# A change to a kernel

A Trainium2 kernel in raw Bass. Each change is traced through the code before it is run; then its result is given, and at the end why.

## The inputs

From the reference program:

~~~python
D_MODEL = 1024
BATCH = 1
SEQ = 256
DEPTH = 2
HEAD_DIM = 64
MIX_WIDTH = D_MODEL
N_HEADS_A = (MIX_WIDTH // 2) // (2 * HEAD_DIM)
DV_A = 2 * HEAD_DIM
N_HEADS_B = (MIX_WIDTH // 2) // HEAD_DIM
DILATED_PATTERNS = ((128, 1), (512, 4), (2048, 16))
N_HEADS_C = (MIX_WIDTH // 2) // HEAD_DIM
MOBA_BLOCK = 256
MOBA_TOPK = 3
MOBA_Q_CHUNK = 16
N_HEADS_D = (MIX_WIDTH // 2) // HEAD_DIM
FORGET_BIAS_INIT = 4.0
Q_BLOCK = 128
NUM_BUCKETS = 32
MAX_DISTANCE = 128
N_BIAS_HEADS = max(N_HEADS_A + N_HEADS_B, N_HEADS_C)
D_FF = -(-8 * D_MODEL // (3 * 256)) * 256
LN_EPS = 1e-5
DEEPNORM_ALPHA = (2 * DEPTH) ** 0.25
DEEPNORM_BETA = (8 * DEPTH) ** -0.25
ATTN_SCALE = HEAD_DIM ** -0.5
AB_SIZES = [N_HEADS_A * 2 * HEAD_DIM, N_HEADS_A * 2 * HEAD_DIM, N_HEADS_A * DV_A,
            N_HEADS_B * HEAD_DIM, N_HEADS_B * HEAD_DIM, N_HEADS_B * HEAD_DIM]
CD_SIZES = [N_HEADS_C * HEAD_DIM] * 3 + [N_HEADS_D * HEAD_DIM] * 3 + [N_HEADS_D]
IN_AB = sum(AB_SIZES)
def setup_inputs(seed=0):
    out = dict(first_inputs(seed))
    for name, value in second_inputs(seed + 1).items():
        if name != "x":
            out[name + "_2"] = value
    return out
def setup_inputs(seed=0):
    import zlib
    import numpy as np
    out = dict(_drawn_inputs(seed))
    spreads = {}
    factors = {'b_ada': 2.987,
     'diff_subln_g': 8.0,
     'forget_b': 24.696,
     'ssd_conv_b_2': 3.359,
     's5_a_re_2': 64.0,
     's5_b_re_2': 2.892,
     's5_b_im_2': 2.887,
     's5_c_re_2': 2.883,
     's5_c_im_2': 2.886,
     's5_b_glu_2': 8.0,
     'attn_q_norm_2': 8.0,
     'attn_k_norm_2': 8.0,
     'attn_rel_bias_2': 8.0,
     'pool_scale_2': 3.12}
    for name, (base, spread) in spreads.items():
        noise = np.random.default_rng([zlib.crc32(name.encode()), seed]).standard_normal(out[name].shape)
        drawn = base * np.exp(spread * noise) if base else spread * noise
        out[name] = jnp.asarray(drawn.astype(out[name].dtype))
    for name, factor in factors.items():
        out[name] = (out[name] * factor).astype(out[name].dtype)
    return out
~~~

## The kernel

This version passes the check below. Parts that the changes do not touch are left out, as marked.

~~~python
from contextlib import ExitStack
import numpy as np
import concourse.bass as bass
from concourse import mybir
F32 = mybir.dt.float32
F32R = mybir.dt.float32r
BF16 = mybir.dt.bfloat16
ACT = mybir.ActivationFunctionType
ALU = mybir.AluOpType
AX = mybir.AxisListType
P = 128
T = 256
TT = T // P
D = 1024
KC = D // P
# ... lines 16 to 19 left out
RING = 3
# ... lines 21 to 26 left out
LAMBDA_INIT = 0.2
# ... lines 28 to 61 left out
    add = np.stack([causal] * 4 + [dilated] * 8 + [causal] * 8).astype(np.float32)
# ... lines 63 to 68 left out
def build_program(nc, a, out):
    ctx = ExitStack()
    with ctx:
# ... lines 72 to 75 left out
        bank = [ctx.enter_context(nc.psum_tensor(f"bank{i}", [P, 512], F32)) for i in range(8)]
# ... lines 77 to 79 left out
        x = sb("x", [P, TT, D])
        t32 = sb("t32", [P, KC, T])
        hH = sb("hH", [P, KC, T], F32R)
        hL = sb("hL", [P, KC, T], F32R)
        mix = sb("mix", [P, 10368])
# ... lines 85 to 88 left out
        ones = sb("ones", [P, P])
# ... lines 90 to 92 left out
        adaC = sb("adaC", [P, 2, 32])
# ... lines 94 to 96 left out
        silc = sb("silc", [P, KC])
        wsmall = sb("wsmall", [P, 2, KC, 8])
# ... lines 99 to 105 left out
        nat = t32[:].rearrange("p k t -> p (k t)").rearrange("p (a n) -> p a n", a=TT)
# ... lines 107 to 114 left out
        qT = carve(mix, 0, KC, T)
        kT = carve(mix, 2048, KC, T)
        v = carve(mix, 4096, TT, D)
# ... lines 118 to 122 left out
        act = carve(mix, 512, 512)
        gsc = carve(mix, 1024, 512)
# ... lines 125 to 136 stand in the diff
        proj_evac = sem("proj_evac")
        ada_step = [sem(f"ada_step{i}") for i in range(2)]
        ada_mm = [sem(f"ada_mm{i}") for i in range(2)]
        ada_out = [sem(f"ada_out{i}") for i in range(2)]
# ... lines 141 to 153 left out
        def ev(name):
            if name not in events:
                events[name] = sem("e_" + name)
            return events[name]
# ... lines 158 to 181 left out
        HEADS = {
            "ab": [(h, 64 * m, 128 * h, 128, h, 128 * h) for h in range(4) for m in range(2)]
# ... lines 184 to 188 left out
        HEAD0 = {"ab": 0, "cd": 16, "odd": 32}
        FLIPS = {"ab": 6, "cd": 4, "odd": 4}
        FLIP_BANK = {"ab": 0, "cd": 0, "odd": 4}
# ... lines 192 to 196 left out
        FLIP0 = {"ab": 0, "cd": 6, "odd": 10}
# ... lines 198 to 200 left out
        ones_col = ones[:, 0:1]
# ... lines 202 to 208 left out
        lam = carve(small, 64, 8)
# ... lines 210 to 213 left out
        neg_lam = small[:, 138:139]
# ... lines 215 to 379 left out
        def even_act(act_e, A, step, transposed, upper_part):
            for k in range(4):
                act_e.wait_ge(ev("conv_done"), k + 1)
                xs = xbcT[:, 2 * k:2 * k + 2, :]
                A(xs, xs, ACT.Silu).then_inc(ev("xbc_silu"), 1)
            A(zn, zn, ACT.Silu).then_inc(ev("z_silu"), 1)
# ... lines 386 to 424 left out
        def even_dve(dve, step, split_py, transposed, lower_part):
            TTn, TS, STT = dve.tensor_tensor, dve.tensor_scalar, dve.scalar_tensor_tensor
# ... lines 427 to 429 left out
            def dt_logs():
# ... lines 431 to 433 left out
                STT(sp8[0], sp8[1], -1.0, sp8[1], ALU.mult, ALU.min).then_inc(ev("dt_abs"), 1)
# ... lines 435 to 481 left out
            for s in range(9):
                if s < 8:
# ... lines 484 to 490 left out
                    STT(w[:, 2 * P:3 * P], upper[:], c1, bc[:, P:T], ALU.subtract, ALU.add).then_inc(ev("arg_done"), 1)
# ... lines 492 to 511 left out
            dve.sem_inc(ev("ssd_done"), 1)
            dve.wait_ge(ev("mag_in"), 1)
            step(dve.memset(magT[:, :, 0:1], 0.0))
            for h in range(2):
# ... lines 516 to 518 left out
                mag = magT.rearrange("p n c -> p (n c)")[:, 512 * h:512 * h + 512]
# ... lines 520 to 526 left out
                dve.tensor_tensor_scan(z[:, 0, :], mag, z[:, 0, :], 0.0, ALU.mult, ALU.add).then_inc(ev("s5_lo"), 1)
                step(dve.tensor_tensor_scan(z[:, 1, :], mag, z[:, 1, :], 0.0, ALU.mult, ALU.add))
                TTn(w[:, 0, :], z[:, 1, :], c5, ALU.mult)
                STT(w[:, 1, :], z[:, 1, :], -1.0, s5, ALU.mult, ALU.mult).then_inc(ev("s5_mine"), 1)
# ... lines 531 to 577 left out
        def odd_dve(dve, step, split_py, transposed, lower_part, attention):
            TTn, TS = dve.tensor_tensor, dve.tensor_scalar
# ... lines 580 to 583 left out
            def head_norm(i, z):
                dve.wait_ge(ev("qk_std"), i + 1)
                step(dve.reciprocal(hstat[:, i, :], hstd[:, i, :]))
# ... lines 587 to 605 left out
            for b in range(2):
                last = TS(kT[:, 2 * b:2 * b + 2, :], bank[2 + b][:].rearrange("p (c t) -> p c t", c=2),
# ... lines 608 to 612 left out
            dve.sem_inc(nat_ready, 2)
# ... lines 614 to 618 left out
        def pooling(pool, step):
# ... lines 620 to 626 left out
            for g, (w, z) in enumerate(zip(POOL_WINDOWS, pooled)):
                step(pool.tensor_scalar(z[:, 16:T], z[:, 16:T], 1.0 / w, None, ALU.mult))
                step(pool.tensor_tensor(z[:, 0:16], z[:, 0:16], poolc[:, 16 * g:16 * g + 16], ALU.mult))
                pool.tensor_tensor(z, z, uTo[:, g, :], ALU.subtract).then_inc(ev("pooled"), 1)
        block = ctx.enter_context(nc.Block())
        @block.sync
        def _(sp):
            def unit(slot, n, src):
                sp.wait_ge(lo_ready, n + (LO0 - RING + 1))
                sp.dma_start(raw[:, slot, :].rearrange("p (k c) -> p k c", k=src.shape[1]), src)\
                    .then_inc(raw_full[slot], 16)
            def qkv(name, w):
                n0 = START[name]
                with sp.Fori(0, 2) as m:
                    with sp.Fori(0, 2) as j:
# ... lines 642 to 649 left out
            def ffn(name):
# ... lines 651 to 659 left out
                with sp.Fori(1, FC - 1) as i:
                    body(i)
                tail = (col_unit(wg, g0 + FF - UC), col_unit(wu, u0 + FF - UC), row_unit(wd, FF - 2 * UC), row_unit(wd, FF - UC))
# ... lines 663 to 680 stand in the diff
            qkv("cd", a["w_in_cd"][0])
            straight("o_cd", [row_unit(o_w["o_cd"], UC * u) for u in range(4)])
# ... lines 683 to 691 left out
            sp.wait_ge(ev("x_final"), 2)
            sp.dma_start(out[0].rearrange("(a p) d -> p a d", p=P), x[:]).then_inc(out_done, 16)
            sp.wait_ge(out_done, 16)
        @block.gpsimd
        def _(pool):
# ... lines 697 to 699 left out
            def ada(l, slot, c0, used):
                pool.wait_ge(ada_step[slot], used)
                pool.dma_start(ada_b[0:1, slot, :], a["b_ada"][l:l + 1, bass.ds(c0, 512)]).then_inc(ada_full[slot], 16)
                pool.dma_start(ada_raw[:, slot, :].rearrange("p (k c) -> p k c", k=KC),
                               a["w_ada"][l][:, bass.ds(c0, 512)].rearrange("(k p) c -> p k c", p=P))\
                    .then_inc(ada_full[slot], 16)
# ... lines 706 to 720 left out
            load(wsmall[:, 1], a["even_w_in_2"][0][:, 1536:1544].rearrange("(k p) c -> p k c", p=P), ev("narrow_in"))
            pool.wait_ge(ev("toep_rows"), 2)
# ... lines 723 to 729 stand in the diff
            ada(0, 1, 3072, 16)
            ada(0, 0, 2560, 24)
            for c in range(1, 4):
                ada(0, 1, 3072 + 512 * c, 16 + 8 * c)
            def load_ln(l, n):
                pool.dma_start(lnv[:, 0, :], a["ln_g"][l, n:n + 1, :].to_broadcast([P, D])).then_inc(ln_loaded, 16)
                pool.dma_start(lnv[:, 1, :], a["ln_b"][l, n:n + 1, :].to_broadcast([P, D])).then_inc(ln_loaded, 16)
            for l in range(2):
                pool.wait_ge(nat_ready, 2 * TR[("o_ab", "o_cd")[l]] + 2)
                load_ln(l, 0)
                if l == 0:
                    pool.dma_start(bias[:, 0:8, :], toep_tile(12, 8)).then_inc(toep_in, 16)
                    ada(0, 0, 5120, 32)
                    with pool.Fori(0, 2) as m:
                        with pool.Fori(0, 4) as j:
                            ada(1, 1, m * 3072 + j * 512, (m * 4 + j) * 8 + 48)
                    ada(0, 0, 5632, 40)
                pool.wait_ge(ln_used, 2 * l + 1)
                load_ln(l, 1)
                if l == 0:
                    with pool.Fori(0, 2) as m:
                        with pool.Fori(0, 2) as j:
                            ada(1, 0, m * 3072 + j * 512 + 2048, (m * 2 + j) * 8 + 48)
# ... lines 753 to 763 left out
            def complex_mul(dst, u, w, tmp):
                step(pool.tensor_tensor(tmp[0], u[0], w[0], ALU.mult))
                step(pool.tensor_tensor(tmp[1], u[1], w[1], ALU.mult))
                step(pool.tensor_tensor(dst[0], tmp[0], tmp[1], ALU.subtract))
# ... lines 768 to 774 left out
            co, si, mag = s5c[:, 0, :], s5c[:, 1, :], s5c[:, 4, :]
            step(pool.tensor_tensor(power(1)[0], mag, co, ALU.mult))
            step(pool.tensor_tensor(power(1)[1], mag, si, ALU.mult))
# ... lines 778 to 780 left out
            step(pool.tensor_tensor(tmp16[0], mag, mag, ALU.mult))
# ... lines 782 to 785 left out
            complex_mul(at(2), (co, si), (co, si), tmp16)
# ... lines 787 to 800 left out
            for j in range(CHUNK):
                k = CHUNK - 1 - j
                pr, pi = (z.unsqueeze(2).to_broadcast([P, 16, 16]) for z in power(k)) if k else (None, None)
                for ri, (one, two, op) in enumerate(((bb[:, 0], bb[:, 1], ALU.subtract), (bb[:, 1], bb[:, 0], ALU.add))):
# ... lines 805 to 853 left out
        def _(act_e):
# ... lines 855 to 862 left out
            def split_py(n):
                split(n % RING, n, n // RING + 1)
            def ada_evac(slot, cnt, gdst=None, cdst=None, b=None):
                act_e.wait_ge(ada_mm[slot], cnt + 2)
                if gdst is not None:
                    A(gdst, bank[b or 7][:], ACT.Copy, bias=1.0).then_inc(ada_out[slot], 1)
                else:
                    A(cdst, bank[b or (0, 3)[slot]][:, 0:4], ACT.Copy).then_inc(ada_out[slot], 1)
            def upper_part(name, g):
# ... lines 872 to 875 left out
                A(hH[:, 2 * g:2 * g + 2, :], t32[:, 2 * g:2 * g + 2, :], ACT.Copy).then_inc(th_ready, 1)
            def transposed(name, scale=None, offset=0.0, groups=4, direct=False):
                for g in range(groups):
                    if not direct:
                        if g % 2 == 0:
                            act_e.wait_ge(tr_done, TRD[name] + g + 2)
                            for c in (2 * g + 2, 2 * g + 3):
                                last = A(t32[:, c, :], bank[TURN_BANK[name] + 1 + g][:, (c % 2) * T:(c % 2) * T + T], ACT.Identity,
                                         scale=scale(c), bias=offset(c) if offset else 0.0)
                            last.then_inc(t32_odd, 1)
                        upper_part(name, g)
                        continue
                    act_e.wait_ge(tr_done, TRD[name] + g + 1)
                    for c in (2 * g, 2 * g + 1):
                        last = A(hH[:, c, :], bank[4 + g][:, (c % 2) * T:(c % 2) * T + T], ACT.Copy,
                                 scale=scale(c) if scale else 1.0)
                    last.then_inc(th_ready, 1)
            def mixer(name, o, l):
# ... lines 894 to 926 left out
                def ada_done(slot, cnt, b):
                    if slot == 0:
                        half, m = (cnt - 2) % 2, (cnt - 2) // 2 % 2
# ... lines 930 to 1019 left out
            def ffn(name, with_ada=False):
# ... lines 1021 to 1024 left out
                def silu(i):
                    act_e.wait_ge(act_mul, i + f) if not (isinstance(i, int) and i + f == 0) else None
                    if name in RFFN:
                        act_e.wait_ge(g_scaled, i + (11 * RFFN[name] + 1))
                        A(sil, gsc, ACT.Silu).then_inc(sil_done, 1)
                    else:
                        A(sil, bank[4][:], ACT.Silu).then_inc(sil_done, 1)
# ... lines 1032 to 1051 left out
                if with_ada:
                    with act_e.Fori(0, 2) as m:
                        with act_e.Fori(0, 4) as j:
                            b = m * 4 + j
                            body(b + 1)
                            ada_evac(1, b + 6, cdst=adaC[:, 1, bass.ds(b * 4, 4)], b=7)
                if with_ada:
                    body(9)
                    ada_evac(0, 4, gdst=gate1[:, 1, 0:512], b=6)
# ... lines 1061 to 1066 left out
                if with_ada:
                    ada_evac(0, 5, gdst=gate1[:, 1, 512:1024], b=6)
# ... lines 1069 to 1087 left out
            def rms_turned(name, scale, direct, early=None):
                square(name, 0)
                split_py(START[name] + 1 if early is None else early)
# ... lines 1091 to 1094 left out
                act_e.wait_ge(row_mm, RMS[name] + 1)
                A(rowR[:], bank[ROW_BANK[name]][:, ROW_AT[name]:ROW_AT[name] + T], ACT.Copy).then_inc(row_ready, 1)
            def load(dst, src):
# ... lines 1098 to 1103 stand in the diff
                n = int(np.prod(src.shape)) // P
                load(rows[at:at + n, :], src.rearrange("a (k p) -> (a k) p", p=P))
            load(rows[C_S5D:C_S5D + 4, :], a["s5_d_2"][0].rearrange("(m g) i -> m (g i)", m=4))
# ... lines 1107 to 1109 left out
            load(rowC[0:16, :], a["s5_a_re_2"][0].rearrange("(n g) p -> n (g p)", g=2))
            load(rowC[16:32, :], a["s5_a_im_2"][0].rearrange("(n g) p -> n (g p)", g=2))
# ... lines 1112 to 1138 stand in the diff
                if l == 1:
                    transposed(p, joined(0, 1), joined(8, 1))
# ... lines 1141 to 1196 left out
        def _(dve):
            step = Chain(dve, v_step)
            TTn, TS, STT = dve.tensor_tensor, dve.tensor_scalar, dve.scalar_tensor_tensor
            def split(slot, n):
# ... lines 1201 to 1203 left out
                TTn(wL[:, slot, :], raw[:, slot, :], wH[:, slot, :].bitcast(F32), ALU.subtract).then_inc(lo_ready, 1)
            def split_py(n):
                split(n % RING, n)
# ... lines 1207 to 1221 stand in the diff
                    dve.wait_ge(ada_full[slot], cnt * 32 - 32)
                    dve.wait_ge(ada_mm[slot], cnt + 1)
                acc = ada_acc[:, slot, :]
                for k in range(lo, hi):
                    if k:
                        dve.wait_ge(ada_step[slot], cnt * 8 + k)
                    STT(acc, ada_raw[:, slot, 512 * k:512 * k + 512], silc[:, k:k + 1], ada_b[:, slot, :] if k == 0 else acc,
                        ALU.mult, ALU.add).then_inc(ada_step[slot], 1)
            def lower_part(r, g):
                dve.wait_ge(th_ready, 4 * r + g + 1)
                TTn(hL[:, 2 * g:2 * g + 2, :], t32[:, 2 * g:2 * g + 2, :], hH[:, 2 * g:2 * g + 2, :].bitcast(F32),
                    ALU.subtract).then_inc(tl_ready, 1)
            def transposed(name, scale=None, offset=None, whole=True, groups=4, direct=False):
                r, base = TR[name], TRD[name]
                if direct:
                    for g in range(groups):
                        dve.wait_ge(th_ready, 4 * r + g + 1)
                        for c in (2 * g, 2 * g + 1):
                            src, upper_c = bank[4 + g][:, (c % 2) * T:(c % 2) * T + T], hH[:, c, :].bitcast(F32)
                            if scale:
                                last = STT(hL[:, c, :], src, scale(c), upper_c, ALU.mult, ALU.subtract)
                            else:
                                last = TTn(hL[:, c, :], src, upper_c, ALU.subtract)
                        last.then_inc(tl_ready, 1)
                    return
                if whole:
                    dve.wait_ge(tr_done, base + groups)
                for g in range(groups):
                    if g % 2 and groups == 4:
                        lower_part(r, g - 1)
                        continue
                    dve.wait_ge(tr_done, base + g + 1)
                    for c in (2 * g, 2 * g + 1):
                        src, dst = bank[TURN_BANK[name] + g][:, (c % 2) * T:(c % 2) * T + T], t32[:, c, :]
                        sc = scale(c) if scale else None
                        if offset:
                            last = TS(dst, src, sc, offset(c), ALU.mult, ALU.add)
                        elif sc is not None:
                            last = TS(dst, src, sc, None, ALU.mult)
                        else:
                            last = dve.tensor_copy(dst, src)
                    last.then_inc(t32_ready, 1)
                    if g:
                        lower_part(r, g - 1)
                lower_part(r, groups - 1)
            def mixer(name, o, l):
                n0, g0, heads = START[name], HEAD0[name], HEADS[name]
                def maxima(i):
                    g, b = g0 + i, heads[i][4]
                    dve.wait_ge(s_ready, g + 1)
                    if b is None:
# ... lines 1273 to 1282 left out
                def normalise(i):
# ... lines 1284 to 1286 left out
                    step(dve.reciprocal(rs[:, g % 4, :], sums[:, g % 4, :]))
                    second = l == 0 and i < 8 and i % 2 == 1
                    if second:
                        step(TS(rs[:, g % 4, :], rs[:, g % 4, :], neg_lam, None, ALU.mult))
                        dve.wait_ge(o_done, g)
                    for tt in range(TT):
                        src, dst = bank[3][:, tt * dv:tt * dv + dv], nat[:, tt, oc:oc + dv]
                        r = rs[:, g % 4, tt:tt + 1]
                        if second:
                            last = STT(dst, src, r, dst, ALU.mult, ALU.add)
                        else:
                            last = TS(dst, src, r, None, ALU.mult)
# ... lines 1299 to 1311 left out
                else:
                    dve.wait_ge(ev("fd_mm"), 1)
                    step(TS(F8[1], bank[7][0:8, 0:T], a8[:, 0:1], -1.0, ALU.add, ALU.mult))
                    STT(F8[0], F8[1], -1.0, F8[1], ALU.mult, ALU.min).then_inc(ev("fd_abs"), 1)
# ... lines 1316 to 1326 left out
                    TTn(F8L[:, 128:384], F8[3], F8H[:, 128:384].bitcast(F32), ALU.subtract).then_inc(ev("forget_lo"), 1)
                dve.wait_ge(flip_out, FLIP0[name] + FLIPS[name])
                for it in range(1, 5):
                    for i in range(4):
# ... lines 1331 to 1360 left out
                        else:
                            if i == 0:
                                split_py(n0 + 14)
                            elif i == 2:
                                split_py(n0 + 15)
                                if l == 0:
                                    dve.wait_ge(ada_out[1], 7)
# ... lines 1368 to 1375 left out
                dve.sem_inc(nat_ready, 2)
                dve.wait_ge(ada_out[0], (5, 11)[l])
# ... lines 1378 to 1406 left out
            def ffn(name, with_ada=False):
                n0, f = START[name], 11 * FFN[name]
                by_row = rowR[:].unsqueeze(1).to_broadcast([P, 2, T])
                halves = lambda z: z.rearrange("p (a t) -> p a t", a=2)
                def scaled(i, n):
                    if name in RFFN:
                        dve.wait_ge(unit_used, n + (USED0 + 1))
                        TTn(halves(gsc), halves(bank[4][:]), by_row, ALU.mult).then_inc(g_scaled, 1)
                def product(i, n):
                    dve.wait_ge(unit_used, n + (USED0 + 1))
                    up = bank[5][:]
                    if name in RFFN:
                        TTn(halves(usc), halves(bank[5][:]), by_row, ALU.mult).then_inc(u_scaled, 1)
# ... lines 1420 to 1424 left out
                def hidden(i, n):
                    product(i, n)
                    TTn(aL[:], halves(act), aH[:].bitcast(F32), ALU.subtract).then_inc(act_lo, 1)
# ... lines 1428 to 1446 left out
                if with_ada:
                    ada(0, 4)
                    body(9)
                    ada(0, 5)
# ... lines 1451 to 1456 left out
                TTn(hL[:, 0:2, :], halves(act), hH[:, 0:2, :].bitcast(F32), ALU.subtract).then_inc(act_lo, 1)
# ... lines 1458 to 1463 left out
            def layer_norm(e, gate, y):
                def gated(tt, h):
                    y_in(tt, h, y)
                    at = slice(512 * h, 512 * h + 512)
                    return TTn(nat[:, tt, at], bank[SUM_BANK[y] + 2 * tt + h][:], gate1[:, gate, at], ALU.mult)
# ... lines 1469 to 1472 left out
                def normalise(tt):
                    dve.wait_ge(std_ready, 2 * e + tt + 1)
                    step(dve.reciprocal(rstd[:, tt:tt + 1], std[:, tt:tt + 1]))
                    TS(x[:, tt, :], x[:, tt, :], mv[:, tt, 0:1], rstd[:, tt:tt + 1], ALU.subtract, ALU.mult).then_inc(nat_ready, 1)
                gated(0, 0)
                step(gated(0, 1))
                step(STT(x[:, 0, :], x[:, 0, :], ALPHA, nat[:, 0, :], ALU.mult, ALU.add))
# ... lines 1480 to 1482 left out
                for h in range(2):
                    at = slice(512 * h, 512 * h + 512)
                    step(gated(1, h))
                    step(STT(x[:, 1, at], x[:, 1, at], ALPHA, nat[:, 1, at], ALU.mult, ALU.add))
# ... lines 1487 to 1492 left out
            def affine(e):
# ... lines 1494 to 1501 left out
                dve.sem_inc(ln_used, 1)
            def residual(add, y, last=False):
                for tt in range(TT):
                    for h in range(2):
                        y_in(tt, h, y)
                        xs = x[:, tt, 512 * h:512 * h + 512]
                        ins = STT(xs, bank[2 * tt + h][:], add, xs, ALU.mult, ALU.add)
# ... lines 1509 to 1511 left out
            def row_scale(name):
                for tt in range(TT):
                    dve.wait_ge(ssq_ready, 2 * RMS[name] + tt + 1)
                    step(dve.reciprocal(rstd[:, tt:tt + 1], std[:, tt:tt + 1]))
                    TS(diag[:, tt, :], ident[:], rstd[:, tt:tt + 1], None, ALU.mult).then_inc(diag_ready, 1)
            def rms_turned(name, scale, direct):
                transposed(name, scale, direct=direct, whole=False)
                split_py(START[name] + 1)
                row_scale(name)
                split_py(START[name] + 2)
# ... lines 1522 to 1539 stand in the diff
            step(dve.memset(toepE[:, 383:384], 0.0))
            dve.tensor_copy(toepE[:, 128:383], relrow[:, 255:0:-1]).then_inc(ev("toep_rows"), 1)
            dve.tensor_tensor_reduce(out=lamrow[:, 0:64], in0=lamrow[:, 0:64], in1=lamrow[:, 64:128], scale=1.0,
# ... lines 1543 to 1557 stand in the diff
            co, si, fr, fi, mag, t5, dt, th, r, sh, t10, t11 = (s5c[:, n, :] for n in range(12))
            dve.wait_ge(ev("s5_dt"), 1)
            step(TTn(th, dt, ai, ALU.mult))
            step(TS(t10, th, 1.0 / (2.0 * np.pi), ROUND_MAGIC, ALU.mult, ALU.add))
            step(TS(t10, t10, ROUND_MAGIC, None, ALU.subtract))
            step(STT(r, t10, -TWO_PI_PARTS[0], th, ALU.mult, ALU.add))
# ... lines 1564 to 1597 stand in the diff
                step(TTn(lnS[:, e, 0:8], lnC[:, 8 * e:8 * e + 8], sc, ALU.mult))
                step(TTn(lnS[:, e, 8:16], lnC[:, 32 + 8 * e:40 + 8 * e], sc, ALU.mult))
                step(TTn(lnS[:, e, 8:16], lnS[:, e, 8:16], sh, ALU.add))
# ... lines 1601 to 1603 left out
            def normed(e):
                name = LN_TR[e]
                transposed(name, lambda c: lnS[:, e, c:c + 1], lambda c: lnS[:, e, 8 + c:9 + c], whole=False)
# ... lines 1607 to 1611 left out
            for l, (p, o, f) in enumerate((("ab", "o_ab", "ff0"), ("cd", "o_cd", "ff1"))):
                if l == 1:
                    normed(1)
# ... lines 1615 to 1620 stand in the diff
                    dve.wait_ge(ada_out[1], 15)
                    join(1, 1, 0)
# ... lines 1623 to 1649 left out
        def _(pe):
            mm = pe.matmul
            def unit_in(slot, n):
                pe.wait_ge(lo_ready, n + (LO0 + 1))
                return (wH[:, slot, :].rearrange("p (k c) -> p k c", k=KC), wL[:, slot, :].rearrange("p (k c) -> p k c", k=KC))
            def cols_unit(slot, n, dst, name=None):
                H, L = unit_in(slot, n)
                for ft in range(2):
                    for k in range(KC):
# ... lines 1659 to 1661 left out
                        for i, (w, h) in enumerate(((wh, hH), (wh, hL), (wl, hH))):
                            last = mm(dst[:, ft * T:ft * T + T], w, h[:, k, :], start=(k == 0 and i == 0),
                                      stop=(k == KC - 1 and i == 2))
                last.then_inc(unit_used, 1)
            def toks_unit(slot, n, dst, name=None):
                H, L = unit_in(slot, n)
                for tt in range(TT):
                    for k in range(KC):
# ... lines 1670 to 1672 left out
                        for i, (h, w) in enumerate(((hh, H), (hh, L), (hl, H))):
                            last = mm(dst[:, tt * UC:tt * UC + UC], h, w[:, k, :], start=(k == 0 and i == 0),
                                      stop=(k == KC - 1 and i == 2))
                last.then_inc(unit_used, 1)
            def part(slot, n, dst, tokens, lo, hi, name=None):
                if lo == 0:
                    pe.wait_ge(lo_ready, n + (LO0 + 1))
                H, L = (w[:, slot, :].rearrange("p (k c) -> p k c", k=KC) for w in (wH, wL))
                for g in range(lo, hi):
                    half, k = g // KC, g % KC
                    at, out_c = slice(half * P, half * P + P), slice(half * T, half * T + T)
                    if name and half == 0 and k % 2 == 0:
# ... lines 1685 to 1689 left out
                    for i, (w, z) in enumerate(pairs):
                        last = mm(dst[:, out_c], w, z, start=(k == 0 and i == 0), stop=(k == KC - 1 and i == 2))
                if hi == 2 * KC:
# ... lines 1693 to 1709 left out
            def rows_last(n, first, second, ready=None):
# ... lines 1711 to 1717 left out
                rows_half(a_slot, *first, 1, False, False).then_inc(unit_used, 1)
                rows_half(b_slot, *second, 1, False, True).then_inc(unit_used, 1)
            def ada(l, slot, cnt, gate, b=None):
                pe.wait_ge(ada_step[slot], cnt * 8 + 8)
                pe.wait_ge(ada_out[slot], cnt + 1)
                acc = ada_acc[:, slot, :]
                if gate:
                    mm(bank[b or 7][:], ones[:], acc, start=True, stop=True).then_inc(ada_mm[slot], 1)
                else:
                    b = bank[b or (0 if slot == 0 else 3)]
                    for u in range(4):
                        last = mm(b[:, u:u + 1], acc[:, u * P:u * P + P], ones_col, start=True, stop=True)
                    last.then_inc(ada_mm[slot], 1)
            def transposed(name, src, chunks=KC):
                for tt in range(TT):
                    if tt and name in XPART:
                        pe.wait_ge(x_part, XPART[name] + 1)
                    else:
                        pe.wait_ge(nat_ready, 2 * TR[name] + tt + 1)
                    for k in range(chunks):
                        at = (k % 2) * T + tt * P
                        dst, piece = bank[TURN_BANK[name] + k // 2][:, at:at + P], src[:, tt, k * P:k * P + P]
                        if tt and k == 4 and name in XPART:
                            pe.wait_ge(nat_ready, 2 * TR[name] + 2)
                        last = pe.transpose(dst, piece, ident[:])
                        if tt and k % 2:
                            last.then_inc(tr_done, 1)
# ... lines 1745 to 1757 left out
            def mixer(name, o, l):
                n0, u0, g0, heads = START[name], PROJ[name], HEAD0[name], HEADS[name]
                def dense(it, lo, hi):
                    for u in range(3):
                        first, end = max(lo - 16 * u, 0), min(hi - 16 * u, 16)
# ... lines 1763 to 1774 left out
                def scores(i):
# ... lines 1776 to 1787 left out
                    mm(sc[:, 128:384], q[:, P:T], k, start=(b is not None), stop=True, skip_group_check=True).then_inc(s_ready, 1)
# ... lines 1789 to 1843 left out
                for it in range(1, 5):
                    for i in range(4):
# ... lines 1846 to 1853 left out
                        if it < 4:
                            dense(it, 12 * i, 12 * i + 12)
                            if l == 0 and (it, i) == (1, 0):
                                pe.wait_ge(ada_out[0], 4)
# ... lines 1858 to 1864 left out
                        else:
                            if i == 0:
                                pe.wait_ge(proj_evac, u0 + 12 + EVAC0)
                            if i == 1:
                                pe.wait_ge(ada_out[1 - l], (7, 10)[l])
# ... lines 1870 to 1932 left out
            def ffn(name, with_ada=False):
# ... lines 1934 to 1953 left out
                if with_ada:
                    body(9)
                    ada(0, 0, 4, True, 6)
# ... lines 1957 to 1963 left out
                if with_ada:
                    ada(0, 0, 5, True, 6)
                rows_last(n0 + 31, (aH, aL, 0), (hH, hL, 0), ready=FC + f)
            def ada_late(b):
                pe.wait_ge(ada_step[1], b * 8 + 56)
                pe.wait_ge(ada_out[1], b + 7)
                for u in range(4):
                    last = mm(bank[7][:, u:u + 1], ada_acc[:, 1, u * P:u * P + P], ones_col, start=True, stop=True)
                last.then_inc(ada_mm[1], 1)
            pe.wait_ge(ev("first_in"), 32)
# ... lines 1974 to 1980 stand in the diff
            pe.wait_ge(ev("dt_rows"), 1)
# ... lines 1982 to 1992 stand in the diff
                if l == 1:
                    transposed(p, x)
# ... lines 1995 to 2025 left out
_SHAPE = (1, T, D)
# ... lines 2027 to 2039 left out
~~~

## The check

Each version is built for the chip and then run in the instruction-level simulator with its race detector on. The run must end, and the outputs must be finite and agree with the reference within bounds. A version can fail by a data race, a semaphore race, a deadlock, NaN or inf, wrong values, a read of memory that it has not written, or a refusal by the build. The simulator fills memory that was never written with NaN and refuses most reads of bytes that still belong to an earlier tile.

## Change 1, to the kernel above

~~~diff
--- before.py
+++ after.py
@@ -125,12 +125,14 @@
         usc = carve(mix, 1536, 512)
         ada_raw = carve(late, 0, 2, KC * 512)
         ada_acc = carve(late, 8192, 2, 512)
-        first_raw = [z.rearrange("p (k c) -> p k c", k=KC) for z in
-                     (ada_raw[:, 0, :], ada_raw[:, 1, :], mix[:, 0:KC * 512], ada_raw[:, 0, :])]
+        first_raw = [[z.rearrange("p (k c) -> p k c", c=512) for z in halves] for halves in
+                     ((ada_raw[:, 0, 0:2048], ada_raw[:, 0, 2048:4096]), (ada_raw[:, 1, 0:2048], ada_raw[:, 1, 2048:4096]),
+                      (mix[:, 0:2048], mix[:, 2048:4096]), (t32[:].rearrange("p k t -> p (k t)"), mix[:, 4096:6144]))]
         lnv = carve(mix, 1024, 2, D)
         PT = carve(late, 4096, 2, 384)
         gate1 = sb("gate1", [P, 2, D])
         ada_b = carve(late, 9216, 2, 512)
+        first_b = gate1[:].rearrange("p a (b c) -> p (a b) c", c=512)
         raw_full = [sem(f"raw_full{i}") for i in range(RING)]
         ada_full = [sem(f"ada_full{i}") for i in range(2)]
         hi_ready, lo_ready, unit_used = sem("hi_ready"), sem("lo_ready"), sem("unit_used")
@@ -663,18 +665,19 @@
                 for u, src in enumerate(tail):
                     n = n0 + 29 + u
                     unit(n % RING, n, src)
-            def first_ada(b, reused):
-                if reused:
-                    sp.wait_ge(ada_step[b % 2], 8)
-                sp.dma_start(ada_b[0:1, b % 2, :], a["b_ada"][0:1, 512 * b:512 * b + 512]).then_inc(ev(f"ada_in{b}"), 16)
-                sp.dma_start(first_raw[b], a["w_ada"][0][:, 512 * b:512 * b + 512].rearrange("(k p) c -> p k c", p=P))\
-                    .then_inc(ev(f"ada_in{b}"), 16)
-            sp.wait_ge(ev("ada_b_zero"), 1)
-            first_ada(0, False)
-            first_ada(1, False)
+            def first_ada(b):
+                for half in range(2):
+                    at = KC // 2 * half
+                    src = a["w_ada"][0][P * at:P * at + D // 2, 512 * b:512 * b + 512]
+                    sp.dma_start(first_raw[b][half], src.rearrange("(k p) c -> p k c", p=P))\
+                        .then_inc(ev(f"ada_in{b}{half}"), 16)
+            first_ada(0)
+            sp.wait_ge(ev("first_b_zero"), 1)
+            sp.dma_start(first_b[0:1].rearrange("p a c -> p (a c)"), a["b_ada"][0:1, 0:2048]).then_inc(ev("first_b"), 16)
+            first_ada(1)
             sp.dma_start(x[:], a["x"][0].rearrange("(a p) d -> p a d", p=P)).then_inc(ev("x_in"), 16)
-            first_ada(2, True)
-            first_ada(3, True)
+            first_ada(2)
+            first_ada(3)
             qkv("ab", a["w_in_ab"][0])
             straight("o_ab", [row_unit(o_w["o_ab"], UC * u) for u in range(4)])
             ffn("ff0")
@@ -723,7 +726,7 @@
             pool.dma_start(toep.ap()[0:20, :], toepA).then_inc(toep_out, 16)
             pool.dma_start(toep.ap()[20:28, :], toepE).then_inc(toep_out, 16)
             pool.wait_ge(toep_out, 32)
-            pool.wait_ge(ev("cols_ready"), 2)
+            pool.wait_ge(ev("cols_tr"), 1)
             pool.dma_start(bias[:, 0:12, :], toep_tile(0, 12)).then_inc(toep_in, 16)
             pool.wait_ge(ada_step[1], 16)
             ada(0, 0, 2048, 16)
@@ -1098,6 +1101,8 @@
                 act_e.dma_start(dst, src).then_inc(ev("rows_in"), 16)
             act_e.dma_start(ident[:], a["k_ident"]).then_inc(ev("first_in"), 16)
             act_e.dma_start(rows_c, a["c"].rearrange("o (k p) -> (o k) p", p=P)).then_inc(ev("first_in"), 16)
+            act_e.wait_ge(ev("c_cols"), 1)
+            A(silc[:], bank[0][:, 0:8], ACT.Silu).then_inc(ev("silc"), 1)
             for at, src in ((C_FF1, a["ffn1_norm_2"]), (C_MIX, a["mix_norm_2"]), (C_FF2, a["ffn2_norm_2"]),
                             (C_CONVB, a["ssd_conv_b_2"]), (C_CONVW, a["ssd_conv_w_2"][0]), (C_SSDN, a["ssd_norm_2"]),
                             (C_GLUB, a["s5_b_glu_2"]), (C_PSCALE, a["pool_scale_2"]), (C_SUBLN, a["diff_subln_g"])):
@@ -1112,27 +1117,26 @@
             load(rowL[0:32, :], a["ln_g"].rearrange("l n (k p) -> (l n k) p", p=P))
             load(rowL[32:64, :], a["ln_b"].rearrange("l n (k p) -> (l n k) p", p=P))
             load(dt2, a["s5_log_dt_2"][0].rearrange("(n g) -> n g", g=2))
-            act_e.wait_ge(ev("c_cols"), 1)
-            A(silc[:], bank[0][:, 0:8], ACT.Silu).then_inc(ev("silc"), 1)
             def first_ada(b):
                 ada_evac(b % 2, b // 2, cdst=adaC[:, 0, 4 * b:4 * b + 4])
             first_ada(0)
             first_ada(1)
             act_e.wait_ge(ev("lam_sums"), 1)
             A(lam[0:1, 2:4], lam[0:1, 0:2], ACT.Exp).then_inc(ev("lam_exp"), 1)
+            first_ada(2)
+            split_py(0)
+            first_ada(3)
+            act_e.wait_ge(ev("scale_ready"), 1)
+            transposed("ab", lambda c: adaC[:, 0, 8 + c:9 + c], lambda c: adaC[:, 0, c:c + 1])
+            split_py(1)
+            split_py(2)
             act_e.wait_ge(ev("cols_ready"), 2)
             step(A(s5c[:, 6, :], colC[:, 32:48], ACT.Exp))
             A(small[0:8, 175:176], a8[:, 2:3], ACT.Exp).then_inc(ev("s5_dt"), 1)
             act_e.wait_ge(ev("s5_angle"), 1)
             step(A(s5c[:, 4, :], s5c[:, 7, :], ACT.Exp))
-            first_ada(2)
             A(s5c[:, 9, :], s5c[:, 8, :], ACT.Sin, scale=0.5).then_inc(ev("s5_sin"), 1)
             A(s5c[:, 1, :], s5c[:, 8, :], ACT.Sin).then_inc(ev("s5_sin"), 1)
-            first_ada(3)
-            act_e.wait_ge(ev("scale_ready"), 1)
-            transposed("ab", lambda c: adaC[:, 0, 8 + c:9 + c], lambda c: adaC[:, 0, c:c + 1])
-            for n in range(RING):
-                split_py(n)
             e = 0
             for l, (p, o, f) in enumerate((("ab", "o_ab", "ff0"), ("cd", "o_cd", "ff1"))):
                 joined = lambda at, e: (lambda c: lnS[:, e, at + c:at + c + 1])
@@ -1207,15 +1211,16 @@
             def ada(slot, cnt, first=None):
                 if first is None:
                     dve.wait_ge(ada_full[slot], cnt * 32 - 32)
-                else:
-                    dve.wait_ge(ev(f"ada_in{first}"), 32)
                 dve.wait_ge(ada_mm[slot], cnt + 1)
                 acc = ada_acc[:, slot, :]
+                rows_b = ada_b[:, slot, :] if first is None else first_b[:, first, :]
                 for k in range(KC):
-                    src = ada_raw[:, slot, 512 * k:512 * k + 512] if first is None else first_raw[first][:, k, :]
+                    if first is not None and k % (KC // 2) == 0:
+                        dve.wait_ge(ev(f"ada_in{first}{2 * k // KC}"), 16)
+                    src = ada_raw[:, slot, 512 * k:512 * k + 512] if first is None else first_raw[first][2 * k // KC][:, k % (KC // 2), :]
                     if k:
                         dve.wait_ge(ada_step[slot], cnt * 8 + k)
-                    STT(acc, src, silc[:, k:k + 1], ada_b[:, slot, :] if k == 0 else acc, ALU.mult, ALU.add)\
+                    STT(acc, src, silc[:, k:k + 1], rows_b if k == 0 else acc, ALU.mult, ALU.add)\
                         .then_inc(ada_step[slot], 1)
             def ada_some(slot, cnt, lo, hi):
                 if lo == 0:
@@ -1522,18 +1527,20 @@
             for s, k in ((lo_ready, LO0), (unit_used, USED0), (proj_evac, EVAC0), (nat_ready, 2), (ada_mm[0], 1),
                          (ada_mm[1], 1), (ada_out[0], 1), (ada_out[1], 1)):
                 dve.sem_inc(s, k)
-            dve.memset(ada_b[:], 0.0).then_inc(ev("ada_b_zero"), 1)
             dve.memset(ones[:], 1.0)
+            dve.memset(first_b[:], 0.0).then_inc(ev("first_b_zero"), 1)
+            dve.memset(ada_b[:], 0.0)
             dve.memset(eps_ln, LN_EPS)
             dve.memset(eps_rms, RMS_EPS)
             dve.memset(zeros[:], 0.0).then_inc(ev("consts"), 1)
             dve.wait_ge(ev("silc"), 1)
+            dve.wait_ge(ev("first_b"), 16)
             ada(0, 0, 0)
-            ada(1, 0, 1)
             dve.wait_ge(setup_in, 16 * SETUP_LOADS)
             dve.wait_ge(ev("rows_in"), 16 * ROW_LOADS)
             dve.tensor_copy(rowC[32:48, :].rearrange("n (g p) -> n g p", g=2), dt2.unsqueeze(2).to_broadcast([16, 2, HD]))\
                 .then_inc(ev("dt_rows"), 1)
+            ada(1, 0, 1)
             dve.wait_ge(ev("toep_mm"), 1)
             TTn(toepA, bank[1][0:20, 0:TOEP], addc, ALU.add).then_inc(ev("toep_rows"), 1)
             dve.tensor_copy(toepE[:, 0:128], relrow[:, 256:257].to_broadcast([8, 128]))
@@ -1543,15 +1550,25 @@
                                      scalar=0.0, op0=ALU.mult, op1=ALU.add, accum_out=lam[0:1, 0:1])
             dve.tensor_tensor_reduce(out=lamrow[:, 128:192], in0=lamrow[:, 128:192], in1=lamrow[:, 192:256], scale=1.0,
                                      scalar=0.0, op0=ALU.mult, op1=ALU.add, accum_out=lam[0:1, 1:2]).then_inc(ev("lam_sums"), 1)
+            ada(0, 1, 2)
+            dve.wait_ge(ev("lam_exp"), 1)
+            step(TTn(lam[0:1, 4:5], lam[0:1, 3:4], lam[0:1, 2:3], ALU.subtract))
+            TS(lam[0:1, 5:6], lam[0:1, 4:5], -LAMBDA_INIT, None, ALU.add).then_inc(ev("lam_row"), 1)
+            ada(1, 1, 3)
             dve.wait_ge(ev("cols_tr"), 1)
             dve.tensor_copy(lnC[:], bank[2][:, 176:240])
             dve.tensor_copy(colC[:], bank[2][:, 128:176]).then_inc(ev("cols_ready"), 1)
             step(dve.tensor_copy(cols[:], bank[2][:, 0:NCOL]))
             TS(cols[:, C_SUBLN:C_SUBLN + 1], cols[:, C_SUBLN:C_SUBLN + 1], 1.0 - LAMBDA_INIT, None, ALU.mult)
             TS(cols[:, C_QN:C_QN + 1], cols[:, C_QN:C_QN + 1], ATTN_SCALE, None, ALU.mult).then_inc(ev("cols_ready"), 1)
-            dve.wait_ge(ev("lam_exp"), 1)
-            step(TTn(lam[0:1, 4:5], lam[0:1, 3:4], lam[0:1, 2:3], ALU.subtract))
-            TS(lam[0:1, 5:6], lam[0:1, 4:5], -LAMBDA_INIT, None, ALU.add).then_inc(ev("lam_row"), 1)
+            split_py(0)
+            dve.wait_ge(ada_out[0], 3)
+            dve.wait_ge(ada_out[1], 3)
+            step(TS(adaC[:, 0, 8:16], adaC[:, 0, 8:16], 1.0, None, ALU.add))
+            dve.sem_inc(ev("scale_ready"), 1)
+            transposed("ab", lambda c: adaC[:, 0, 8 + c:9 + c], lambda c: adaC[:, 0, c:c + 1], whole=False)
+            split_py(1)
+            split_py(2)
             dve.wait_ge(ev("lam_col"), 1)
             dve.tensor_copy(neg_lam, bank[2][:, 256:257])
             ar, ai = colC[:, 0:16], colC[:, 16:32]
@@ -1564,34 +1581,27 @@
             step(STT(r, t10, -TWO_PI_PARTS[1], r, ALU.mult, ALU.add))
             step(STT(r, t10, -TWO_PI_PARTS[2], r, ALU.mult, ALU.add))
             step(TS(r, r, 3.1415925, -3.1415925, ALU.min, ALU.max))
-            TTn(th, dt, ar, ALU.mult).then_inc(ev("s5_angle"), 1)
-            ada(0, 1, 2)
-            ada(1, 1, 3)
-            dve.wait_ge(ada_out[0], 3)
-            dve.wait_ge(ada_out[1], 3)
-            step(TS(adaC[:, 0, 8:16], adaC[:, 0, 8:16], 1.0, None, ALU.add))
-            dve.sem_inc(ev("scale_ready"), 1)
-            transposed("ab", lambda c: adaC[:, 0, 8 + c:9 + c], lambda c: adaC[:, 0, c:c + 1], whole=False)
-            for n in range(RING):
-                split_py(n)
-            dve.wait_ge(ev("s5_sin"), 2)
-            step(TTn(t10, sh, sh, ALU.mult))
-            step(TS(co, t10, -2.0, 1.0, ALU.mult, ALU.add))
-            step(TTn(t10, mag, co, ALU.mult))
-            step(TS(t10, t10, -1.0, None, ALU.add))
-            step(TTn(t11, mag, si, ALU.mult))
-            step(TTn(th, ar, ar, ALU.mult))
-            step(TTn(r, ai, ai, ALU.mult))
-            step(TTn(th, th, r, ALU.add))
-            step(dve.reciprocal(t5, th))
-            step(TTn(th, t10, ar, ALU.mult))
-            step(TTn(r, t11, ai, ALU.mult))
-            step(TTn(th, th, r, ALU.add))
-            step(TTn(fr, th, t5, ALU.mult))
-            step(TTn(th, t11, ar, ALU.mult))
-            step(TTn(r, t10, ai, ALU.mult))
-            step(TTn(th, th, r, ALU.subtract))
-            step(TTn(fi, th, t5, ALU.mult))
+            step(TTn(th, dt, ar, ALU.mult))
+            dve.sem_inc(ev("s5_angle"), 1)
+            def s5_factors():
+                dve.wait_ge(ev("s5_sin"), 2)
+                step(TTn(t10, sh, sh, ALU.mult))
+                step(TS(co, t10, -2.0, 1.0, ALU.mult, ALU.add))
+                step(TTn(t10, mag, co, ALU.mult))
+                step(TS(t10, t10, -1.0, None, ALU.add))
+                step(TTn(t11, mag, si, ALU.mult))
+                step(TTn(th, ar, ar, ALU.mult))
+                step(TTn(r, ai, ai, ALU.mult))
+                step(TTn(th, th, r, ALU.add))
+                step(dve.reciprocal(t5, th))
+                step(TTn(th, t10, ar, ALU.mult))
+                step(TTn(r, t11, ai, ALU.mult))
+                step(TTn(th, th, r, ALU.add))
+                step(TTn(fr, th, t5, ALU.mult))
+                step(TTn(th, t11, ar, ALU.mult))
+                step(TTn(r, t10, ai, ALU.mult))
+                step(TTn(th, th, r, ALU.subtract))
+                step(TTn(fi, th, t5, ALU.mult))
             def join(e, l, at):
                 sh, sc = adaC[:, l, at:at + 8], adaC[:, l, at + 8:at + 16]
                 step(TS(sc, sc, 1.0, None, ALU.add))
@@ -1615,6 +1625,8 @@
                 mixer(p, o, l)
                 layer_norm(e, 0, o)
                 normed(e)
+                if l == 0:
+                    s5_factors()
                 ffn(f, with_ada=(l == 0))
                 if l == 0:
                     dve.wait_ge(ada_out[0], 7)
@@ -1974,7 +1986,6 @@
             pe.transpose(bank[0][:, 0:8], rows_c, ident[0:8, 0:8]).then_inc(ev("c_cols"), 1)
             pe.wait_ge(ev("consts"), 1)
             ada(0, 0, 0, False)
-            ada(0, 1, 0, False)
             pe.wait_ge(setup_in, 16 * SETUP_LOADS)
             pe.wait_ge(ev("rows_in"), 16 * ROW_LOADS)
             mm(bank[1][0:20, 0:TOEP], table, onehot, start=True, stop=True).then_inc(ev("toep_mm"), 1)
@@ -1982,11 +1993,12 @@
             pe.transpose(bank[2][:, 0:NCOL], rows, ident[0:NCOL, 0:NCOL])
             pe.transpose(bank[2][:, 176:240], rowL, ident[0:64, 0:64])
             pe.transpose(bank[2][:, 128:176], rowC, ident[0:48, 0:48]).then_inc(ev("cols_tr"), 1)
+            ada(0, 1, 0, False)
+            pe.wait_ge(ev("x_in"), 16)
+            transposed("ab", x)
+            ada(0, 0, 1, False)
             pe.wait_ge(ev("lam_row"), 1)
             mm(bank[2][:, 256:257], ones[0:1, :], lam[0:1, 5:6], start=True, stop=True).then_inc(ev("lam_col"), 1)
-            ada(0, 0, 1, False)
-            pe.wait_ge(ev("x_in"), 16)
-            transposed("ab", x)
             ada(0, 1, 1, False)
             pe.wait_ge(ada_out[0], 3)
             for l, (p, o, f) in enumerate((("ab", "o_ab", "ff0"), ("cd", "o_cd", "ff1"))):
~~~

### Trace

1. The diff in order.
 - Carves: `first_raw` becomes four pairs of 2048-column halves. Block 3 moves from `ada_raw` slot 0 to `t32` plus `mix[:, 4096:6144]`. `first_b` views `gate1` as [P, 4, 512].
 - SP: two DMAs per block on `ada_in{b}{half}`, one bias DMA on `first_b`; the waits on `ada_b_zero` and `ada_step` go.
 - Pool: `cols_ready` >= 2 becomes `cols_tr` >= 1 before `bias[:, 0:12, :]` is loaded.
 - ACT: `silc` moves ahead of most row loads; `first_ada(2)`, `first_ada(3)`, the "ab" turn and the splits move ahead of the S5 exponentials.
 - DVE `ada`: waits per half, bias from `first_b`.
 - DVE setup: memsets reordered, `ada(1, 0, 1)` after `dt_rows`, the `lam_row` block before the `cols_tr` block, the turn before the S5 angle, S5 factors deferred to layer 0.
 - PE: `ada(0, 1, 0)` after `cols_tr`; the "ab" transposes and `ada(0, 0, 1)` before the lambda matmul into `bank[2][:, 256:257]`.

2. Shapes of the halves. `ada_raw[:, 0, 0:2048]` with c=512 gives k=4. `t32` is 8·256 = 2048 floats, also k=4. In SP, half 1 has at=4, rows 512 to 1023, and "(k p)" with p=128 gives k=4. In DVE, `2 * k // KC` is 0 for k=0..3 and 1 for k=4..7, with `k % 4` inside. The wait is taken at k=0 and k=4, for 16, the full count of one DMA. All four blocks fit.

3. Is `first_b` written before it is read? `first_b` is memset on all partitions, then `first_b_zero`; SP waits for that, writes row 0 with 2048 values, and DVE waits `first_b` >= 16 before `ada(0, 0, 0)`. The memset is ordered before the read through that chain. The printed writes of `gate1` by ACT come later, in `ada_evac` with `gdst`. Matching names and counts close it.

4. Could `t32` be overwritten while block 3 is still read? DVE reads it in `ada(1, 1, 3)` at k=0..3. DVE first writes `t32` in `transposed("ab")`, after `ada_out[1]` >= 3, which follows the matmul that waited on `ada_step[1]` >= 16. ACT's odd groups wait for `scale_ready`, later still. Closed. Whether staging rows share `t32` or `mix[:, 0:6144]` depends on carves left out.

5. Do the ada counts close without a cycle?
 - DVE `ada(0,0,0)` brings `ada_step[0]` to 8; PE waits 8 and `ada_out[0]` >= 1, the seed; `ada_mm[0]` becomes 2 and ACT's `first_ada(0)` passes.
 - PE's `ada(0,1,0)` follows `cols_tr`, which needs `dt_rows`; DVE gives that before `ada(1,0,1)`. Then `ada_step[1]` = 8 and `ada_mm[1]` = 2.
 - DVE `ada(0,1,2)` waits `ada_mm[0]` >= 2, met. PE transposes after `x_in`, then `ada(0,0,1)` on 16.
 - ACT gives `lam_exp` after `lam_sums` and before `first_ada(2)`; DVE's `lam_row` follows, PE's lambda matmul, then `ada(0,1,1)`.
 - DVE's `split_py(0)` follows ACT's, which stands before `first_ada(3)`. `scale_ready` then releases ACT.
 - `cols_ready` is 2 before ACT's S5 wait, and `s5_dt`, `s5_angle`, `s5_sin` follow in turn. No cycle appears.

6. Does the earlier turn collide with a PSUM bank of `ada`? Turns take four banks from `TURN_BANK["ab"]`, whose value is left out. The old order put `ada(0, 1, 1)` into bank 3 after the turn and before its evacuation, so "ab" could not have included bank 3; a span of four that avoids bank 3 among eight is banks 4 to 7. `ada` uses 0 and 3. The turn is clear of them.

7. What now orders the lambda matmul against readers of bank 2? PE writes `bank[2][:, 0:NCOL]`, `[:, 176:240]`, `[:, 128:176]`, then gives `cols_tr`. DVE reads those with `dve.tensor_copy(lnC[:], bank[2][:, 176:240])`, `colC` and `cols`. Formerly these copies preceded `TS(lam[0:1, 5:6], ...).then_inc(ev("lam_row"), 1)` on DVE, and the increment on the later instruction held PE off. Now the DVE order is: `ada(0, 1, 2)`, `lam_exp`, `lam_row`, `ada(1, 1, 3)`, `cols_tr`, and only then the three copies.

8. Can PE reach the matmul early? After `cols_tr` PE does `ada(0, 1, 0)`, the turn, `ada(0, 0, 1)` (needs `ada_step[0]` >= 16, given before `lam_row`), then `pe.wait_ge(ev("lam_row"), 1)` and `mm(bank[2][:, 256:257], ...)`. None of these depends on the copies.

9. Is the opposite order enforced, the matmul finished before the copies? DVE waits before the copies are `ada_mm[1]` >= 2, met by `ada(0, 1, 0)` before the lambda matmul; `ada_in3` halves, from DMA; and `ada_step[1]`, its own. `cols_tr` is older too. The first DVE wait on the matmul is `lam_col`, and `ada_mm[1]` = 3 is first visible through `ada_out[1]` >= 3; both come after the copies. So PE's write and DVE's reads of bank 2 stand unordered both ways.

10. Do disjoint columns save it? Column 256 is outside the columns read, but all 128 output partitions are shared. The Trainium skill's PSUM page makes the hazard bank × quadrant: a TensorE write and a VectorE read there collide whatever the columns, and the guard has to be by bank. In likely timing the matmul runs during the eight passes of `ada(1, 1, 3)`, so an actual overlap may be rare; the ordering is nevertheless missing on every schedule.

11. Remaining places. Pool's `cols_tr` orders the bias load behind PE's reads of the rows, but no longer behind DVE's `lamrow` reductions, which follow the second `toep_rows`; whether `lamrow` lies in `bias` is left out. Deferred `s5_factors` reads `colC` and `s5c` after the layer-0 mixer; their carves and the consumer's wait are left out too. `s5_angle` after `step` still follows the write. Values are otherwise unchanged.

12. Forecast: arithmetic and liveness hold, and the printed lines leave one fault, the lambda matmul into bank 2 unordered with DVE's three copies from bank 2, since `lam_row` no longer follows them. An ordering-based detector should report a PSUM bank conflict; a detector that needs real overlap in time could let it through.

Verdict before the run: it fails with a data race (chance of passing: 22 in 100).

### Result

The version failed with a data race.

~~~text
PsumBankConflict: PSUM bank conflict (core 0): DVE READ(bank2) and the earlier PE WRITE(bank2) both use PSUM bank 2, partitions 0-31, and nothing orders them: the earlier instruction is PE instruction #34 and engine DVE is only synchronized with PE instructions through #13.
Prior Instruction I-4619 :  PE Matmult wait:S[e_lam_row]>=1 out=[dt.float32@bank2_set+256:[[512, 128], [1, 1]]] in=[dt.float32@s_small_set+69:[[512, 1], [1, 1]], dt.float32@s_ones_set:[[128, 1], [1, 128]]] start_tensor_calc=True stop_tensor_calc=True tile_size=(32, 128) tile_position=(0, 0)  update:S[e_lam_col]++1
Current Instruction I-2639 : DVE TensorCopy wait:S[e_cols_tr]>=1 out=[dt.float32@s_lnC_set:[[64, 128], [1, 64]]] in=[dt.float32@bank2_set+176:[[512, 128], [1, 64]]] 
~~~

## Trying a fix

Steps 7 to 10 found this: PE #34 is the lambda matmul, and DVE, synchronized through #13, starts the lnC copy. PE needs cols_ready >= 2, which keeps the new DVE order. The neg_lam read of bank 2 now follows split_py(2) and likely needs its early place again.

~~~diff
--- before.py
+++ after.py
@@ -1565,4 +1565,6 @@
             dve.wait_ge(ada_out[0], 3)
             dve.wait_ge(ada_out[1], 3)
+            dve.wait_ge(ev("lam_col"), 1)
+            dve.tensor_copy(neg_lam, bank[2][:, 256:257])
             step(TS(adaC[:, 0, 8:16], adaC[:, 0, 8:16], 1.0, None, ALU.add))
             dve.sem_inc(ev("scale_ready"), 1)
@@ -1570,6 +1572,4 @@
             split_py(1)
             split_py(2)
-            dve.wait_ge(ev("lam_col"), 1)
-            dve.tensor_copy(neg_lam, bank[2][:, 256:257])
             ar, ai = colC[:, 0:16], colC[:, 16:32]
             co, si, fr, fi, mag, t5, dt, th, r, sh, t10, t11 = (s5c[:, n, :] for n in range(12))
@@ -1999,4 +1999,5 @@
             ada(0, 0, 1, False)
             pe.wait_ge(ev("lam_row"), 1)
+            pe.wait_ge(ev("cols_ready"), 2)
             mm(bank[2][:, 256:257], ones[0:1, :], lam[0:1, 5:6], start=True, stop=True).then_inc(ev("lam_col"), 1)
             ada(0, 1, 1, False)
~~~

The second cols_ready increment follows all three copies, so the matmul is ordered behind them. DVE reaches it using only the earlier ada_mm[1] = 2, so no cycle arises. lam_col precedes ada(0, 1, 1), hence ada_out[1] >= 3, so the moved neg_lam copy adds no dependency. The weaker Pool wait against lamrow and the deferred s5_factors rest on left-out lines and may hide a second fault. Chance of passing: 73 in 100.

The patched version passed the check.

The run confirms that the conflict is gone; the patched version was not run on a chip. Waiting for `cols_ready` cures the fault. It gives up overlap of the lambda matmul, and `ada(0, 1, 1)` behind it, with the copies. Moving the `lam_row` block below them would also serve. The `neg_lam` hunk guesses at left-out lines and is unproven alone. "using only the earlier ada_mm[1] = 2" is false: DVE also waits for `ada_in3` and `cols_tr`.

## Why change 1 failed

The deciding rule comes from the Trainium skill's PSUM page: two engines may not use one bank and quadrant unless something orders them, whatever the columns. Before the change, the increment of `lam_row` stood behind DVE's copies in DVE's own order, so PE's one wait for it also protected those reads.

On a chip the page gives `PSUM_COLLISION` and mostly wrong reads if the accesses overlap; whether these do is not run.

The trace in hindsight. The forecast was right. Steps 7 to 9 decided it, and they hold.

The result settles step 12's doubt: the detector asks for ordering, not overlap in time. Step 4's staging carves and step 11's `lamrow`, `colC` and `s5c` carves rested on left-out lines; the patched version leaves those changes in place and passes in the simulator, so the check finds no fault there.

To carry over. When a semaphore increment is moved earlier on its engine, list the instructions it used to follow: here `lam_row` also kept PE's write to bank 2 behind DVE's reads of other columns.
